# A change to a kernel

A Trainium2 kernel in raw Bass. Each change is traced through the code before it is run; then its result is given, and at the end why.

## The inputs

From the reference program:

~~~python
D_MODEL = 1024
BATCH = 1
SEQ = 256
DEPTH = 2
N_MIXERS = 2
N_A = (DEPTH + N_MIXERS - 1) // N_MIXERS
N_B = DEPTH // N_MIXERS
RWKV_HEAD = 64
RWKV_HEADS = D_MODEL // RWKV_HEAD
D_DECAY_LORA = max(32, int(round(1.8 * D_MODEL ** 0.5 / 32)) * 32)
D_AAA_LORA = max(32, int(round(1.8 * D_MODEL ** 0.5 / 32)) * 32)
D_MV_LORA = max(32, int(round(1.3 * D_MODEL ** 0.5 / 32)) * 32)
D_GATE_LORA = max(32, int(round(0.6 * D_MODEL ** 0.8 / 32)) * 32)
GN_EPS = RWKV_HEAD * 1e-5
ATT_HEADS = 16
ATT_HEAD_DIM = D_MODEL // ATT_HEADS
KV_LATENT = 128
IDX_HEADS = 8
IDX_DIM = 64
TOPK_MAX = 256
TOPK_DIV = 4
Q_BLOCK = 128
DSA_PROJ = ATT_HEADS * ATT_HEAD_DIM + KV_LATENT + IDX_HEADS * IDX_DIM + IDX_DIM + IDX_HEADS
REL_BUCKETS = 32
REL_MAX_DIST = 128
FFN_HIDDEN = -(-8 * D_MODEL // (3 * 256)) * 256
DEEPNORM_ALPHA = (2 * DEPTH) ** 0.25
DEEPNORM_BETA = (8 * DEPTH) ** -0.25
LN_EPS = 1e-5
DEPTH_2 = 4
N_MIXERS_2 = 3
N_FOX_LAYERS = (DEPTH_2 + 2) // 3
def setup_inputs(seed=0):
    out = dict(first_inputs(seed))
    for name, value in second_inputs(seed + 1).items():
        if name != "x":
            out[name + "_2"] = value
    return out
def setup_inputs(seed=0):
    import zlib
    import numpy as np
    out = dict(_drawn_inputs(seed))
    spreads = {}
    factors = {'rwkv_w1': 5.678,
     'rwkv_w2': 6.048,
     'rwkv_a1': 2.706,
     'rwkv_a2': 2.688,
     'rwkv_k_k': 5.525,
     'rwkv_k_a': 3.451,
     'rwkv_lnx_g': 4.338,
     'rwkv_lnx_b': 4.184,
     'dsa_kv_norm': 6.44,
     'fox_q_gain_2': 8.0,
     'fox_k_gain_2': 8.0,
     'gla_o_gain_2': 4.555,
     'gdn_o_gain_2': 5.702}
    for name, (base, spread) in spreads.items():
        noise = np.random.default_rng([zlib.crc32(name.encode()), seed]).standard_normal(out[name].shape)
        drawn = base * np.exp(spread * noise) if base else spread * noise
        out[name] = jnp.asarray(drawn.astype(out[name].dtype))
    for name, factor in factors.items():
        out[name] = (out[name] * factor).astype(out[name].dtype)
    return out
~~~

## The kernel

This version passes the check below. Parts that the changes do not touch are left out, as marked.

~~~python
from contextlib import ExitStack, contextmanager
import numpy as np
import concourse.bass as bass
from concourse import mybir
F32 = mybir.dt.float32
F32R = mybir.dt.float32r
U32 = mybir.dt.uint32
ALU = mybir.AluOpType
ACT = mybir.ActivationFunctionType
AX_X = mybir.AxisListType.X
P = 128
T = 256
NT = T // P
D = 1024
KD = D // P
COLS = 512
# ... lines 17 to 58 left out
class Core:
# ... lines 60 to 82 left out
        self.ps = ctx.enter_context(nc.psum_tensor("ps", [P, 8, COLS], F32))
# ... lines 84 to 109 left out
        hi = self.hth_at if at_hi is None else at_hi
# ... lines 111 to 115 left out
    def plan(self, name, w, blocks, direct=False):
        ktot = w.shape[0] // P
        job = []
# ... lines 119 to 130 left out
        self.jobs.setdefault(name, []).extend(job)
# ... lines 132 to 158 left out
    def split_lo(self, dve, hi, lo, c):
# ... lines 160 to 163 left out
        self.nc.vector.tensor_tensor(lo[:, s, 0:c["nk"], 0:c["width"]], self.raw[:, c["slot"], 0:c["nk"], 0:c["width"]],
                                     hi[:, s, 0:c["nk"], 0:c["width"]].bitcast(F32), ALU.subtract).then_inc(self.lo_done, 1)
    def keep_warm(self, n, bank=3, moving=None):
# ... lines 167 to 169 left out
    def products(self, c, j, t, hi, lo, xh, xl, out, start, stop):
        nc, s, w, k, tok = self.nc, c["idx"] % NSPL, c["width"], c["k0"] + j, slice(t * P, t * P + P)
        nc.tensor.matmul(out(t)[:, 0:w], xh[:, k, tok], hi[:, s, j, 0:w], start=start, stop=False)
        nc.tensor.matmul(out(t)[:, 0:w], xh[:, k, tok], lo[:, s, j, 0:w], start=False, stop=False)
        return nc.tensor.matmul(out(t)[:, 0:w], xl[:, k, tok], hi[:, s, j, 0:w], start=False, stop=stop)
    def mm_block(self, pe, blk, hi, lo, xh, xl, out, ready=None, stop=True, between=None):
        for i, c in enumerate(blk):
            pe.wait_ge(self.lo_done, c["idx"] + 1)
            for t in range(NT):
                if ready is not None:
                    ready(t, c["k0"] + c["nk"])
                for j in range(c["nk"]):
                    r = self.products(c, j, t, hi, lo, xh, xl, out, c is blk[0] and j == 0,
                                      stop and c is blk[-1] and j == c["nk"] - 1)
            r.then_inc(self.used, 1)
            if between is not None:
                between(i)
    def mm_tiles(self, pe, blk, hi, lo, xh, xl, out, tail, tile0=None, ready=None, between=None):
        head, tail = blk[:len(blk) - tail], blk[len(blk) - tail:]
        self.mm_block(pe, head, hi, lo, xh, xl, out, ready, stop=False)
        for t in range(NT):
            for i, c in enumerate(tail):
# ... lines 192 to 195 left out
                for j in range(c["nk"]):
                    end = c is tail[-1] and j == c["nk"] - 1
                    r = self.products(c, j, t, hi, lo, xh, xl, out, not head and i == 0 and j == 0, end)
# ... lines 199 to 202 left out
                    if between is not None:
                        between(t, i, j)
# ... lines 205 to 208 left out
        def sem(what):
            if what not in sems:
                sems[what] = nc.alloc_semaphore(f"{name}_{what}", num=self.numbers.pop(0))
            return sems[what]
# ... lines 213 to 221 left out
        self.eng, self.sem, self.n = eng, sem, 0
# ... lines 223 to 233 left out
class Ada:
    def __init__(self, core, at, items, sums, turn, turn_at=0):
        self.core, self.items = core, items
        self.sums = core.ps[:, sums, :]
        self.turned = core.ps[:, turn, turn_at:turn_at + 4 * len(items)]
        self.part = [core.place("ada_part", [P, COLS], at + 2048 * i) for i in range(min(2, len(items)))]
    def pe_sums(self, pe, sem, n):
        core = self.core
# ... lines 242 to 244 left out
        for c in core.mod[l, b]:
            pe.wait_ge(core.wsem[c["slot"]], core.landed(c))
            for j in range(c["nk"]):
                k = c["k0"] + j
                r = core.nc.tensor.matmul(self.sums[32 * j:32 * j + 32, :], core.condz[:, k, :],
                                          core.raw[:, c["slot"], j, :], start=(k < KG), stop=(k >= KG))
            r.then_inc(core.direct, 1)
    def pe_turn(self, pe, sem, n):
        core = self.core
        pe.wait_ge(sem("ada_part"), n + 1)
        for j in range(COLS // P):
            r = core.nc.tensor.matmul(self.turned[:, 4 * n + j:4 * n + j + 1], self.part[n % 2][:, j * P:j * P + P],
                                      core.c("ones")[:, 0:1], start=True, stop=True)
        r.then_inc(sem("ada_turn"), 1)
    def act_part(self, act, sem, n):
        core = self.core
# ... lines 261 to 264 left out
        core.nc.scalar.copy(self.part[n % 2][:, :], self.sums).then_inc(sem("ada_part"), 1)
    def dve_cols(self, dve, sem):
        core, nb = self.core, COLS // P
# ... lines 268 to 270 left out
        while n < len(self.items):
# ... lines 272 to 276 left out
            core.nc.vector.scalar_tensor_tensor(core.modc[:, l, nb * b:nb * b + w], self.turned[:, nb * n:nb * n + w], one(b),
# ... lines 278 to 283 left out
    nc, a, ps = core.nc, core.a, core.ps
# ... lines 285 to 362 left out
class Splits:
    def __init__(self, core, names, ahead=None):
        self.core = core
        self.hi, self.lo = core.split_rings()
        self.chunks = [c for name in names for blk in core.jobs[name] for c in blk]
        taken = core.ahead.pop(names[0], 0)
        if taken:
            self.hi, self.lo = core.rings
        core.rings = self.hi, self.lo
# ... lines 372 to 384 left out
    def dve(self, dve, n):
        while self.done["dve"] < min(n, len(self.chunks)):
            self.core.split_lo(dve, self.hi, self.lo, self.chunks[self.done["dve"]])
# ... lines 388 to 390 left out
class Turned:
    def __init__(self, core, split, src):
        self.core, self.split, self.src = core, split, src
        self.hi, self.lo = core.act_pair()
    def pe(self, pe, sem):
        nc, ps = self.core.nc, self.core.ps
# ... lines 397 to 409 left out
    def dve(self, dve, sem):
        for b in range(KD // 2):
# ... lines 412 to 415 left out
            self.core.nc.vector.tensor_tensor(self.lo[:, two, :], halves(self.core.ps[:, 4 + b, :]), self.hi[:, two, :].bitcast(F32),
# ... lines 417 to 419 left out
    def between(self, pe, sem):
        return None
class Out:
    def __init__(self, core, tag, split, name, src, base=0, gate=None, tmp=None):
        self.core, self.tag, self.split, self.src, self.base, self.gate, self.tmp = core, tag, split, src, base, gate, tmp
        self.job = core.jobs[name]
        self.e0, self.e1 = split.last(self.job[0]), split.last(self.job[1])
    def s(self, sem, what):
        return sem(f"{self.tag}_{what}")
    def bank(self, n, t):
        return 2 * ((self.base + n) % 2) + t
    def pe(self, pe, sem, between=None):
        core, s, y = self.core, self.split, self.src
        y.pe(pe, sem)
        core.mm_block(pe, self.job[0], s.hi, s.lo, y.hi, y.lo, lambda t: core.ps[:, self.bank(0, t), :], y.ready(pe, sem), between=y.between(pe, sem))
# ... lines 435 to 441 left out
        core.mm_tiles(pe, self.job[1], s.hi, s.lo, y.hi, y.lo, lambda t: core.ps[:, self.bank(1, t), :], 2, self.s(sem, "tile0"), None, between)
# ... lines 443 to 450 left out
    def dve(self, dve, sem):
        self.src.dve(dve, sem)
        self.split.dve(dve, self.e0 + 3)
        dve.wait_ge(self.core.used, self.job[0][-1]["idx"] + 1)
# ... lines 455 to 458 left out
        core, nc = self.core, self.core.nc
# ... lines 460 to 467 left out
    def tile(self, dve, sem, t):
        if t == 0:
            dve.wait_ge(self.s(sem, "tile0"), 1)
        else:
            dve.wait_ge(self.core.used, self.job[1][-1]["idx"] + 1)
        self.residual(dve, sem, 1, t)
class Norm:
    def __init__(self, core, tag, out, name, at):
        self.core, self.tag, self.out, self.job, self.split = core, tag, out, core.jobs[name], out.split
        self.hi, self.lo = core.act_pair()
        self.first = out.split.first(self.job[0])
        st = core.place("nstat", [P, 64], at)
# ... lines 480 to 490 left out
    def turn(self, pe, sem, src, t):
        core, nc, ps = self.core, self.core.nc, self.core.ps
        for h in range(2):
            for j in range(4):
                k = 4 * h + j
                r = nc.tensor.transpose(ps[:, 4 + 2 * t + h, j * P:j * P + P], src[:, t, k * P:k * P + P], core.c("ident"))
            r.then_inc(self.s(sem, "turn"), 1)
    def block(self, pe, sem, between):
        core, s = self.core, self.split
        core.mm_tiles(pe, self.job[0], s.hi, s.lo, self.hi, self.lo, lambda t: core.ps[:, self.out.bank(0, t), :], 2, None,
                      lambda t, k: pe.wait_ge(self.s(sem, "xlo"), 2 * t + k // 4), between)
    def bank(self, t, h, j):
        return self.core.ps[:, 4 + 2 * t + h, j * P:j * P + P]
    def scaled_high(self, act, sem, scale, t, h):
        act.wait_ge(self.s(sem, "turn"), 2 * t + h + 1)
# ... lines 506 to 509 left out
    def scaled_low(self, dve, sem, scale, t, h):
        dve.wait_ge(self.s(sem, "xhi"), 2 * t + h + 1)
        for j in range(4):
            k, tok = 4 * h + j, slice(t * P, t * P + P)
            r = self.core.nc.vector.scalar_tensor_tensor(self.lo[:, k, tok], self.bank(t, h, j), scale[:, k:k + 1], self.hi[:, k, tok].bitcast(F32),
# ... lines 515 to 529 left out
    def squares(self, act, sem):
        for t in range(NT):
            act.wait_ge(self.xdone(sem), NT + t + 1)
            self.core.nc.scalar.activation(self.dump[:, t, :], self.core.x[:, t, :], ACT.Square, accum_out=self.ss[:, t:t + 1]).then_inc(self.s(sem, "ss"), 1)
# ... lines 534 to 582 left out
class LnRms(Norm):
    def __init__(self, core, tag, out, name, ln, scale, at, after):
        super().__init__(core, tag, out, name, at + 8192)
        self.ln, self.scale, self.after = ln, scale, after
# ... lines 587 to 593 left out
    def pe(self, pe, sem):
        def between(t, i, j):
# ... lines 596 to 602 left out
        self.block(pe, sem, between)
    def act(self, act, sem):
# ... lines 605 to 609 left out
        for t in range(NT):
            self.core.nc.scalar.activation(self.dump[:, t, :], self.core.x[:, t, :], ACT.Square, accum_out=self.ss[:, t:t + 1]).then_inc(self.s(sem, "ss"), 1)
# ... lines 612 to 638 left out
class Ln(Norm):
    def __init__(self, core, tag, out, name, ln, mod, at, after=None):
        super().__init__(core, tag, out, name, at + 16384)
        self.ln, self.mod, self.after = ln, mod, after
# ... lines 643 to 651 left out
    def pe(self, pe, sem):
        def between(t, i, j):
# ... lines 654 to 660 left out
        self.block(pe, sem, between)
    def high(self, act, sem, t, h):
        nc, tok, four = self.core.nc, slice(t * P, t * P + P), slice(4 * h, 4 * h + 4)
        act.wait_ge(self.s(sem, "turn"), 2 * t + h + 1)
# ... lines 665 to 670 left out
    def low(self, dve, sem, t, h):
        tok, four = slice(t * P, t * P + P), slice(4 * h, 4 * h + 4)
        dve.wait_ge(self.s(sem, "xhi"), 2 * t + h + 1)
        self.core.nc.vector.tensor_tensor(self.lo[:, four, tok], self.full[:, four, tok], self.hi[:, four, tok].bitcast(F32),
# ... lines 675 to 690 left out
        nc, core = self.core.nc, self.core
# ... lines 692 to 709 left out
        nc, core = self.core.nc, self.core
# ... lines 711 to 723 left out
class Rest:
    def __init__(self, core, norm, dst, side, scaled, silu=None):
        self.core, self.norm, self.dst, self.side, self.scaled, self.silu = core, norm, dst, side, scaled, silu
        self.split, self.job = norm.split, norm.job
    def run(self, who, n, eng, sem):
        if (who, n) in self.side:
            self.side[who, n](eng, sem)
    def bank(self, n, t):
        return self.norm.out.bank(n, t)
    def pe(self, pe, sem):
        core, s, x = self.core, self.split, self.norm
        x.pe(pe, sem)
        self.run("pe", 0, pe, sem)
# ... lines 737 to 743 stand in the diff
        if self.scaled:
            act.wait_ge(self.norm.s(sem, "rms"), 1)
        at = 0
        for n, blk in enumerate(self.job):
            w = blk[0]["width"]
            plain = w if self.silu is None else max(0, min(w, self.silu - at))
            self.split.act(act, self.split.last(blk) + NSPL)
            act.wait_ge(self.core.used, blk[-1]["idx"] + 1)
            for t in range(NT):
                scale = self.norm.rs[:, t:t + 1] if self.scaled else 1.0
# ... lines 754 to 759 left out
            self.run("act", n, act, sem)
            at += w
    def dve(self, dve, sem):
        self.norm.dve(dve, sem)
        for n, blk in enumerate(self.job):
            self.split.dve(dve, self.split.last(blk) + NSPL)
            self.run("dve", n, dve, sem)
    def pool(self, pool, sem):
        self.norm.pool(pool, sem)
        self.run("pool", 0, pool, sem)
class Gated:
    def __init__(self, core, norm, gh, gl, at):
        self.core, self.norm, self.hi, self.lo = core, norm, gh, gl
        self.split, self.job, self.nb = norm.split, norm.job, len(norm.job)
        self.act_s = core.place("ffn_s", [P, 2, NT, T], at)
        self.h_s = core.place("ffn_h", [P, 2, NT, T], at + 4096)
    def bank(self, n, t):
        return self.core.ps[:, self.norm.out.bank(n, t), :]
    def turn(self, pe, sem, n):
        pe.wait_ge(sem("h"), NT * (n + 1))
        if n >= 2:
            pe.wait_ge(sem("glo"), n - 1)
        for j in range(2):
            for t in range(NT):
                r = self.core.nc.tensor.transpose(self.core.ps[:, 4 + n % 2, j * T + t * P:j * T + t * P + P],
                                                  self.h_s[:, n % 2, t, j * P:j * P + P], self.core.c("ident"))
        r.then_inc(sem("hturn"), 1)
    def pe(self, pe, sem):
        core, s, x = self.core, self.split, self.norm
        x.pe(pe, sem)
        for n in range(1, self.nb):
            if n >= 2:
                pe.wait_ge(sem("h"), NT * (n - 1))
            core.mm_block(pe, self.job[n], s.hi, s.lo, x.hi, x.lo, lambda t: self.bank(n, t))
            self.turn(pe, sem, n - 1)
        pe.wait_ge(sem("h"), NT * (self.nb - 1))
    def between(self, pe, sem):
# ... lines 797 to 799 left out
    def act(self, act, sem):
        nc, at = self.core.nc, self.split.first(self.job[0])
# ... lines 802 to 804 left out
        self.norm.act(act, sem)
        for n in range(self.nb):
            self.split.act(act, at + 2 * n + 4)
            act.wait_ge(self.core.used, self.job[n][-1]["idx"] + 1)
# ... lines 809 to 816 left out
    def dve(self, dve, sem):
        nc, at = self.core.nc, self.split.first(self.job[0])
        def low(n):
            dve.wait_ge(sem("ghi"), n + 1)
            nc.vector.tensor_tensor(self.lo[:, 2 * n:2 * n + 2, :], halves(self.core.ps[:, 4 + n % 2, :]),
                                    self.hi[:, 2 * n:2 * n + 2, :].bitcast(F32), ALU.subtract).then_inc(sem("glo"), 1)
        self.norm.dve(dve, sem)
# ... lines 824 to 838 left out
class Tiles:
    def __init__(self, core, src, banks):
        self.core, self.src, self.banks = core, src, banks
        self.hi, self.lo = core.act_pair()
    def turn(self, pe, sem, t):
        core, nc, ps = self.core, self.core.nc, self.core.ps
        for h in range(2):
            for j in range(4):
                k = 4 * h + j
                r = nc.tensor.transpose(ps[:, self.banks[t] + h, j * P:j * P + P], self.src[:, t, k * P:k * P + P], core.c("ident"))
            r.then_inc(sem("y_turn"), 1)
    def four(self, x, t, h):
        return x[:, 4 * h:4 * h + 4, t * P:t * P + P]
    def bank(self, t, h):
        return self.core.ps[:, self.banks[t] + h, :].rearrange("p (k t) -> p k t", t=P)
# ... lines 854 to 856 left out
    def low(self, dve, sem, t, h):
        dve.wait_ge(sem("y_hi"), 2 * t + h + 1)
        self.core.nc.vector.tensor_tensor(self.four(self.lo, t, h), self.bank(t, h), self.four(self.hi, t, h).bitcast(F32),
                                          ALU.subtract).then_inc(sem("y_lo"), 1)
class OutTiles(Out):
    def __init__(self, core, split, name, y):
        super().__init__(core, "y", split, name, y)
        self.list = [c for blk in self.job for c in blk]
    def bank(self, n, t):
        return 2 * (1 - t) + n % 2
    def part(self, pe, sem, m, t):
        core, s, c, y = self.core, self.split, self.list[m], self.src
# ... lines 869 to 871 left out
        for j in range(KG):
            r = core.products(c, j, t, s.hi, s.lo, y.hi, y.lo, lambda t: core.ps[:, self.bank(m // 2, t), :],
# ... lines 874 to 878 left out
    def pe(self, pe, sem, between=None):
# ... lines 880 to 898 left out
def stage_seam(core, before, name, scale, at, dst, side, silu=None, ahead=None):
# ... lines 900 to 906 left out
    body = Rest(core, Rms(core, "m", out, name, scale, at), dst, side, True, silu)
    with core.stage(f"{prev}_{name}") as (block, sem):
        @block.sync
        def _(sp):
            core.issue(sp, out.job[-1][-1]["g"] + 1)
            sp.wait_ge(sem("y_turn"), 4)
            body.run("sync", 0, sp, sem)
            core.issue(sp, body.job[-1][-1]["g"] + 1 + NRAW)
# ... lines 915 to 934 left out
def stage_ffn(core, l, before, name, dst, side, scale=None, at=None, silu=None, ahead=None, bias=None):
# ... lines 936 to 944 left out
    back = Out(core, "z", split, f"ffn_out{l}", Gated(core, ln, gh, gl, gy), 1, (l, GT2), tmp)
    if scale is None:
        norm = Ln(core, "n", back, name, (l, 1), (l + 1, SH1, SC1), lead, ln)
    else:
        norm = LnRms(core, "n", back, name, (l, 1), scale, at, ln)
    body = Rest(core, norm, dst, side, scale is not None, silu)
    with core.stage(f"{prev}_{name}") as (block, sem):
        @block.sync
        def _(sp):
            core.issue(sp, out.job[-1][-1]["g"] + 1)
            sp.wait_ge(sem("y_turn"), KD // 2)
            ln.sync(sp, sem)
            core.issue(sp, back.job[0][0]["g"] + 1)
            norm.sync(sp, sem)
            core.issue(sp, body.job[0][0]["g"] + 1 + NRAW)
            sp.wait_ge(core.used, back.job[-1][-1]["idx"] + 1)
            if bias is not None:
                BiasTable(core).fetch(sp, sem, bias)
            body.run("sync", 0, sp, sem)
            core.issue(sp, body.job[-1][-1]["g"] + 1 + NRAW)
# ... lines 965 to 979 left out
def stage_last(core, before):
# ... lines 981 to 983 left out
    core.at_end = True
    with core.stage("last") as (block, sem):
        @block.sync
        def _(sp):
            dst = core.a["out"].rearrange("a (i p) d -> p (a i) d", p=P)
            core.issue(sp, out.job[-1][-1]["g"] + 1)
# ... lines 990 to 1020 left out
def stage_rwkv_in(core, m, h, dx, xs, low_w):
    nc, a, ps = core.nc, core.a, core.ps
    w1, a1, g1 = low_w
    job = [blk for n in "rkv" for blk in core.jobs[f"rwkv_{n}"]]
    chunks = [c for blk in job for c in blk]
    per = len(chunks) // 3
    used = lambda n: chunks[n]["idx"] + 1
    hi, lo = core.split_rings()
    xh, xl = core.act_pair()
    part = [slice(q * KG, q * KG + KG) for q in range(2)]
    with core.stage("rwkv_in") as (block, sem):
# ... lines 1032 to 1056 left out
        def _(pe):
            core.keep_warm(12, 3, core.x[:, 0, 0:COLS])
            for n, blk in enumerate(job):
# ... lines 1060 to 1062 left out
                core.mm_block(pe, blk, hi, lo, xh, xl, lambda t: ps[:, 2 * (n % 2) + t, :], ready)
# ... lines 1064 to 1077 left out
        def _(dve):
# ... lines 1079 to 1091 left out
            steps(lambda c: core.split_lo(dve, hi, lo, c), lambda n: None, operand, mixed)
            mixed(3)
def stage_rwkv_lora(core, m, w, h, dx, xs, low_w, at, items):
    nc, a, ps = core.nc, core.a, core.ps
    w1, a1, g1 = low_w
    kk, rows, st = w["kk"], w["rows"], w["st"]
# ... lines 1098 to 1202 left out
def stage_rwkv_prepare(core, m, w, items):
    nc, a, ps = core.nc, core.a, core.ps
# ... lines 1205 to 1208 left out
    with core.stage("rwkv_prepare") as (block, sem):
# ... lines 1210 to 1213 left out
        def _(pe):
# ... lines 1215 to 1220 left out
            pe.wait_ge(sem("exps"), 2)
# ... lines 1222 to 1225 left out
            pe.wait_ge(sem("exps"), 3)
# ... lines 1227 to 1230 left out
        def _(act):
            act.wait_ge(sem("cum"), 2)
            for t in range(NT):
# ... lines 1234 to 1236 left out
                nc.scalar.activation(ep[:, t, :], c_in, ACT.Exp).then_inc(sem("exps"), 1)
                nc.scalar.activation(en[:, t, :], c_in, ACT.Exp, scale=-1.0).then_inc(sem("exps"), 1)
                nc.scalar.activation(ex[:, t, :], c_ex, ACT.Exp).then_inc(sem("exps"), 1)
# ... lines 1240 to 1248 left out
        def _(dve):
# ... lines 1250 to 1253 left out
            for t in range(NT):
                dve.wait_ge(sem("exps"), 3 * t + 3)
# ... lines 1256 to 1261 left out
class MidMemory:
    def __init__(self, core, m, w):
# ... lines 1264 to 1266 left out
        self.turned = core.place("turned", [P, 2 * NT, KD, 2, P], at)
# ... lines 1268 to 1280 left out
def stage_rwkv_mid(core, m, w, items):
    nc, ps = core.nc, core.ps
    mm = MidMemory(core, m, w)
    gram, turned, kgram, low, up, state = mm.gram, mm.turned, mm.kgram, mm.low, mm.up, mm.state
# ... lines 1285 to 1295 left out
    half = lambda r_: slice(r_ * COLS, r_ * COLS + COLS)
# ... lines 1297 to 1299 left out
    with core.stage("rwkv_mid") as (block, sem):
# ... lines 1301 to 1308 left out
        def _(pe):
# ... lines 1310 to 1318 left out
            def turn(u):
                t, p = units[u]
                if u >= 2:
                    pe.wait_ge(sem("turned"), u - 1)
                for i, src in enumerate((w["kk"], m.r, m.a, m.k)):
                    r = nc.tensor.transpose(ps[:, u % 2, i * P:i * P + P], src[:, t, p * P:p * P + P], core.c("ident"))
                r.then_inc(sem("turn"), 1)
            def grams(u, i, done):
                t, p = units[u]
                for x in range(2):
                    ch = slice(64 * x, 64 * x + 64)
                    r = nc.tensor.matmul(ps[:, pair_bank(u) + x, i * T:i * T + T], turned[ch, 2 + t, p, i, :],
                                         turned[ch, 1 - t, p, :, :].rearrange("p a t -> p (a t)"), start=True, stop=True)
                r.then_inc(sem(done), 1)
            def b_grams(u):
                pe.wait_ge(sem("turned"), u + 1)
# ... lines 1335 to 1476 left out
        def _(act):
# ... lines 1478 to 1499 left out
            def square(q):
# ... lines 1501 to 1504 left out
                nc.scalar.activation(mm.square[:, r_, :], Y[:, t, half(r_)], ACT.Square).then_inc(sem("square"), 1)
            for u, (t, p) in enumerate(units):
                act.wait_ge(sem("turn"), u + 1)
                nc.scalar.copy(turned[:, slots(t), p, :, :].rearrange("p i a t -> p i (a t)"),
                               ps[:, u % 2, :].rearrange("p (i t) -> p i t", i=2)).then_inc(sem("turned"), 1)
# ... lines 1510 to 1573 left out
        def _(dve):
# ... lines 1575 to 1616 left out
            def y(q):
# ... lines 1618 to 1621 left out
                v.tensor_tensor(Y[:, t, half(r_)], Y[:, t, half(r_)], ps[:, r_, :], ALU.add).then_inc(sem("y"), 1)
# ... lines 1623 to 1629 left out
            def right(r_):
                dve.wait_ge(sem("rhs_mm"), r_ + 1)
                v.tensor_tensor(rhs[1][:, half(r_)], rhs[1][:, half(r_)], ps[:, r_, :], ALU.add).then_inc(sem("rhs"), 1)
# ... lines 1633 to 1644 left out
            def gated(q):
# ... lines 1646 to 1653 left out
                v.tensor_tensor(out, out, gl[:, t, half(r_)], ALU.mult).then_inc(sem("out"), 1)
                dve.wait_ge(sem("out"), 3 * q + 2)
                v.tensor_tensor(out, out, bvg[:, t, half(r_)], ALU.add).then_inc(sem("out"), 1)
# ... lines 1657 to 1724 left out
class BiasTable:
    def __init__(self, core):
        self.core = core
# ... lines 1728 to 1737 left out
    def store(self, pool, sem):
        a, gpsimd = self.core.a, self.core.nc.gpsimd
        pool.wait_ge(sem("u"), 1)
        gpsimd.dma_start(a["bias_row"], self.u).then_inc(sem("row"), 16)
        pool.wait_ge(sem("row"), 16)
# ... lines 1743 to 1746 left out
def stage_dsa_prepare(core, w, items):
    nc, a, ps = core.nc, core.a, core.ps
    proj, st, ckv, kdup = w["proj"], w["st"], w["ckv"], w["kdup"]
# ... lines 1750 to 1752 left out
    with core.stage("dsa_prepare") as (block, sem):
# ... lines 1754 to 1776 left out
                r.then_inc(sem("turn"), 1)
# ... lines 1778 to 1780 left out
        def _(act):
            for t in range(NT):
                nc.scalar.activation(ckv[:, t, :], proj[:, t, c_kv:c_kv + LAT], ACT.Square, accum_out=st[:, t:t + 1]).then_inc(sem("ss"), 1)
# ... lines 1784 to 1787 left out
                act.wait_ge(sem("turn"), b + 1)
# ... lines 1789 to 1815 left out
    nc, ps = core.nc, core.ps
# ... lines 1817 to 1883 left out
def stage_dsa_attend(core, w, items):
    nc, ps = core.nc, core.ps
# ... lines 1886 to 1888 left out
    with core.stage("dsa_attend") as (block, sem):
# ... lines 1890 to 1927 left out
                r.then_inc(sem("turn"), 1)
# ... lines 1929 to 1945 left out
        def _(dve):
            def top(n):
# ... lines 1948 to 1952 left out
                    dve.wait_ge(sem("turn"), n - 1)
                for j in range(4):
                    nc.vector.tensor_tensor_reduce(out=lg[:, n % 2, j, 0:nk],
                                                   in0=ps[:, 2 * (n % 2) + j // 2, (j % 2) * T:(j % 2) * T + nk],
                                                   in1=bm[:, n % 2, j, 0:nk], scale=1.0, scalar=-3.0e38,
                                                   op0=ALU.add, op1=ALU.max, accum_out=mx[:, 4 * n + j:4 * n + j + 1]).then_inc(sem("max"), 1)
# ... lines 1959 to 1973 left out
                dve.wait_ge(sem("turn"), n + 1)
# ... lines 1975 to 1984 left out
        def _(act):
            def exps(n):
                t, g = units[n]
                nk = P * (t + 1)
                act.wait_ge(sem("nmax"), n + 1)
                for j in range(4):
                    nc.scalar.activation(lg[:, n % 2, j, 0:nk], lg[:, n % 2, j, 0:nk], ACT.Exp,
                                         bias=mx[:, 32 + 4 * n + j:33 + 4 * n + j],
                                         accum_out=sm[:, 4 * n + j:4 * n + j + 1]).then_inc(sem("exp"), 1)
            exps(0)
            for n in range(len(units)):
                if n + 1 < len(units):
                    exps(n + 1)
# ... lines 1998 to 2037 left out
def fox_sides(core, w, i):
    nc, a, ps = core.nc, core.a, core.ps
    st, sq, gains, fb, lf, tmp = w["st"], w["sq"], w["gains"], w["fb"], w["lf"], w["tmp"]
# ... lines 2041 to 2043 left out
    side = {}
    def on(eng, n):
        def add(fn):
            side[eng, n] = fn
# ... lines 2048 to 2093 left out
    def squares(s):
        def fn(act, sem):
# ... lines 2096 to 2102 left out
            nc.scalar.activation(sq[:, :, :], qk[s], ACT.Square).then_inc(sem("sq"), 1)
        return fn
    def sums(s):
        def fn(dve, sem):
            dve.wait_ge(sem("sq"), s + 1)
            nc.vector.reduce_sum(st[:, 16 * s:16 * s + 16], by_head(sq), axis=AX_X).then_inc(sem("sums"), 1)
            dve.wait_ge(sem("sums"), s + 1)
# ... lines 2110 to 2125 left out
    def norm(s):
        def fn(dve, sem):
# ... lines 2128 to 2130 left out
            nc.vector.tensor_tensor(x, x, bc_in(rn, P), ALU.mult).then_inc(sem("norm"), 1)
        return fn
    def turn(s):
        def fn(pe, sem):
            pe.wait_ge(sem("norm"), s + 1)
            pe.wait_ge(sem("gains"), 2)
            if s:
                pe.wait_ge(sem("qk_out"), KD // 2)
            for b in range(KD // 2):
                for j in range(2):
                    for t in range(NT):
                        k = 2 * b + j
                        r = nc.tensor.transpose(ps[:, 4 + b, j * T + t * P:j * T + t * P + P], qk[s][:, t, k * P:k * P + P], core.c("ident"))
                r.then_inc(sem("qk_turn"), 1)
        return fn
    def turned(s):
# ... lines 2147 to 2154 left out
    for s in range(2):
        side["act", 2 + 2 * s] = squares(s)
        side["dve", 3 + 2 * s] = sums(s)
        side["dve", 4 + 2 * s] = norm(s)
        side["pe", 5 + 2 * s] = turn(s)
        side["act", 5 + 2 * s] = turned(s)
    return side
class FoxMix(Mixer):
    def __init__(self, core, w):
        self.core, self.w = core, w
        self.y = Tiles(core, w["o"], (0, 4))
        self.units = [(t, g) for t in range(NT) for g in range(2)]
    def bank(self, n):
        return (0, 1, 2, 0)[n]
# ... lines 2169 to 2180 left out
    def turn(self, pe, sem, n):
        core, t = self.core, self.units[n][0]
        pe.wait_ge(sem("exp"), 4 * (n + 1))
        if n >= 2:
            pe.wait_ge(sem("pt"), n)
        for b in range(t + 1):
            for j in range(4):
                bank = 4 + n if t == 0 else 4 + b
                r = core.nc.tensor.transpose(core.ps[:, bank, j * P:j * P + P], self.w["lg"][:, n, j, b * P:b * P + P], core.c("ident"))
        r.then_inc(sem("turn"), 1)
# ... lines 2191 to 2222 left out
    def act(self, act, sem, split):
# ... lines 2224 to 2226 left out
        for n, (t, g) in enumerate(self.units):
            act.wait_ge(sem("nmax"), n + 1)
            for j in range(4):
                nk = P * (t + 1)
                nc.scalar.activation(lg[:, n, j, 0:nk], lg[:, n, j, 0:nk], ACT.Exp, bias=mx[:, 16 + 4 * n + j:17 + 4 * n + j],
                                     accum_out=sm[:, 4 * n + j:4 * n + j + 1]).then_inc(sem("exp"), 1)
# ... lines 2233 to 2239 left out
        eng.wait_ge(sem("turn"), n + 1)
        if n >= 2:
            eng.wait_ge(sem("o_mm"), n - 1)
        bank = 4 + n if t == 0 else 4
        copy(pt[:, n % 2, 0:t + 1, :, :].rearrange("p b h t -> p b (h t)"), self.core.ps[:, bank:bank + 1 + t, :]).then_inc(sem("pt"), 1)
    def dve(self, dve, sem, split):
        nc, w = self.core.nc, self.w
        lg, mx, sm, o = w["lg"], w["mx"], w["sm"], w["o"]
        def top(n):
            t, g = self.units[n]
            dve.wait_ge(sem("logits"), n + 1)
            for j in range(4):
                nc.vector.tensor_tensor_reduce(out=lg[:, n, j, 0:P * (t + 1)], in0=self.cell(n, j), in1=w[f"gate{t}"][:, 4 * g + j, :],
                                               scale=1.0, scalar=-3.0e38, op0=ALU.add, op1=ALU.max,
                                               accum_out=mx[:, 4 * n + j:4 * n + j + 1]).then_inc(sem("max"), 1)
# ... lines 2255 to 2282 left out
def fox(core, layer, i, before):
# ... lines 2284 to 2302 left out
    w["sq"] = core.place("sq", [P, NT, D], at)
# ... lines 2304 to 2312 left out
LH = 4
LV = 256
GLA_N = 3 * D + 16
def gla_sides(core, w, i):
    nc, a, ps = core.nc, core.a, core.ps
    q, k, gl, la, tmp = w["q"], w["k"], w["gl"], w["la"], w["tmp"]
    ep, en, qt, kt, glt, up = w["ep"], w["en"], w["qt"], w["kt"], w["glt"], w["up"]
    side = {}
    def on(eng, n):
        def add(fn):
            side[eng, n] = fn
# ... lines 2324 to 2379 left out
    def _(pe, sem):
# ... lines 2381 to 2383 left out
        for h in range(LH):
# ... lines 2385 to 2388 left out
    def _(act, sem):
        for t in range(NT):
            act.wait_ge(sem("cum"), t + 1)
            nc.scalar.activation(ep[:, t, :], ps[:, (4, 7)[t], :], ACT.Exp, scale=1.0 / 16).then_inc(sem("exps"), 1)
            nc.scalar.activation(en[:, t, :], ps[:, (4, 7)[t], :], ACT.Exp, scale=-1.0 / 16).then_inc(sem("exps"), 1)
        act.wait_ge(sem("across"), 1)
        nc.scalar.activation(w["across"][:, :], ps[:, 5, 0:LH], ACT.Exp, scale=1.0 / 16).then_inc(sem("across_e"), 1)
    @on("dve", 4)
    def _(dve, sem):
        dve.wait_ge(sem("taken"), 3 * NT)
        for t in range(NT):
            dve.wait_ge(sem("exps"), 2 * t + 2)
# ... lines 2401 to 2403 left out
    def _(pe, sem):
        pe.wait_ge(sem("fold"), 4)
        pe.wait_ge(sem("across_e"), 1)
        for b in range(LH):
# ... lines 2408 to 2413 left out
    def _(act, sem):
        for b in range(LH):
            act.wait_ge(sem("qk_turn"), b + 1)
            nc.scalar.copy((qt, kt)[b // 2][:, 2 * (b % 2):2 * (b % 2) + 2, :], ps[:, 4 + b, :].rearrange("p (k t) -> p k t", t=T)).then_inc(sem("qk_out"), 1)
    return side
class GlaMix(Mixer):
    def __init__(self, core, w):
        self.core, self.w = core, w
        self.y = Tiles(core, w["o"], (0, 4))
    def values(self, pe, sem, t):
        w = self.w
        for h in range(LH):
# ... lines 2426 to 2430 left out
    def pe(self, pe, sem, out):
        nc, ps, w = self.core.nc, self.core.ps, self.w
        for t in range(NT):
            tok = slice(t * P, t * P + P)
            for h in range(LH):
                r = nc.tensor.matmul(ps[:, t, h * P:h * P + P], w["kt"][:, h, tok], w["qt"][:, h, tok], start=True, stop=True)
            r.then_inc(sem("gram"), 1)
        for h in range(LH):
# ... lines 2439 to 2446 left out
        self.core.keep_warm(4, 6)
        pe.wait_ge(sem("oz"), 2)
        self.y.turn(pe, sem, 0)
        out.part(pe, sem, 0, 0)
        out.part(pe, sem, 1, 0)
        pe.wait_ge(sem("oz"), 4)
        self.y.turn(pe, sem, 1)
        out.part(pe, sem, 2, 0)
    def act(self, act, sem, split):
        nc, ps, w = self.core.nc, self.core.ps, self.w
        def squares(t):
# ... lines 2458 to 2464 stand in the diff
        for t in range(NT):
            for h in range(2):
                self.y.high(act, sem, t, h)
    def dve(self, dve, sem, split):
# ... lines 2469 to 2475 stand in the diff
            dve.wait_ge(sem("gz"), t + 1)
            for c in range(2):
                for h in (2 * c, 2 * c + 1):
                    cols = slice(h * LV, h * LV + LV)
                    r = nc.vector.scalar_tensor_tensor(o[:, t, cols], ps[:, 2 + 2 * t + c, (h % 2) * LV:(h % 2) * LV + LV],
                                                       st[:, 8 + LH * t + h:9 + LH * t + h], z[:, t, cols], ALU.mult, ALU.mult)
                r.then_inc(sem("oz"), 1)
        nc.vector.memset(w["at"][:, :, :, :], 0.0).then_inc(sem("zero"), 1)
        dve.wait_ge(sem("zero"), 1)
        for t in range(NT):
            dve.wait_ge(sem("gram"), t + 1)
            nc.vector.copy_predicated(w["at"][:, t, :, :], bc_out(self.core.c("tri"), LH).bitcast(U32),
# ... lines 2488 to 2492 left out
        for t in range(NT):
            x = z[:, t, :].rearrange("p (h j) -> p h j", j=LV)
            nc.vector.tensor_tensor(x, x, bc_out(w["rows"][:, :], LH), ALU.mult).then_inc(sem("gz"), 1)
# ... lines 2496 to 2504 left out
    def pool(self, pool, sem):
        st = self.w["st"]
        for t in range(NT):
            four = slice(8 + LH * t, 8 + LH * t + LH)
            pool.wait_ge(sem("ms_o"), t + 1)
            self.core.nc.gpsimd.tensor_tensor(st[:, four], st[:, four], self.core.c("mhalf")[:, 0:LH], ALU.pow).then_inc(sem("rstd_o"), 1)
def gla(core, layer, i, before):
# ... lines 2512 to 2526 left out
    for name, shape in (("glt", [33, T]), ("up", [33, COLS]), ("la", [P, NT, COLS]), ("tmp", [P, NT, COLS]), ("ep", [P, NT, COLS]),
                        ("en", [P, NT, COLS]), ("across", [P, LH]), ("qt", [P, LH, T]), ("kt", [P, LH, T])):
# ... lines 2529 to 2535 left out
    for name, shape in (("at", [P, NT, LH, P]), ("state", [P, LH, LV]), ("sq", [P, NT, LH, LV]), ("st", [P, 16])):
# ... lines 2537 to 2544 left out
def gdn_sides(core, w, i):
    nc, ps = core.nc, core.ps
    u, ut, acc = w["u"], w["ut"], w["acc"]
    side = {}
    def turn(pe, sem, c):
        pe.wait_ge(sem("taken"), NT * (c + 2))
        if c:
            pe.wait_ge(sem("ut"), 2 * c)
        for b in range(2):
            for j in range(2):
                for t in range(NT):
                    k = 4 * c + 2 * b + j
                    r = nc.tensor.transpose(ps[:, 4 + b, j * T + t * P:j * T + t * P + P], u[:, t, k * P:k * P + P], core.c("ident"))
            r.then_inc(sem("u_turn"), 1)
    def turned(act, sem, c):
# ... lines 2560 to 2564 left out
    def conv(dve, sem, c):
# ... lines 2566 to 2568 left out
        if c >= 2:
            dve.wait_ge(sem("back"), 2 * (c - 1))
# ... lines 2571 to 2584 left out
    def back(pe, sem, c):
        pe.wait_ge(sem("silu"), c + 1)
        if c == 0:
            pe.wait_ge(sem("gc"), 4)
        if c:
            pe.wait_ge(sem("back"), 2 * c)
        for b in range(2):
            for j in range(2):
                for t in range(NT):
                    r = nc.tensor.transpose(ps[:, 6 + b, t * T + j * P:t * T + j * P + P], acc[:, c % 2, 2 * b + j, t * P:t * P + P], core.c("ident"))
            r.then_inc(sem("turn_back"), 1)
    def backed(act, sem, c):
        for b in range(2):
            act.wait_ge(sem("turn_back"), 2 * c + b + 1)
            at = (2 * c + b) * T
            nc.scalar.copy(u[:, :, at:at + T], ps[:, 6 + b, :].rearrange("p (i d) -> p i d", d=T)).then_inc(sem("back"), 1)
    def step(eng, c, first, last):
        def fn(e, sem):
            if c > 0 and last[0] is silu:
                silu(e, sem, c - 1)
            if c < 2:
                first(e, sem, c)
            if c > 0:
                last[-1](e, sem, c - 1)
        return fn
    def also(eng, n, fn):
        before = side.get((eng, n))
        def both(e, sem):
            if before is not None:
                before(e, sem)
# ... lines 2615 to 2621 stand in the diff
    a, ab, st, g, sc, vec, sq = core.a, w["ab"], w["st"], w["g"], w["sc"], w["vec"], w["sq"]
    am, qk, rows = w["am"], w["qk"], w["row_bc"]
    small = lambda at: ps[:, 7, at:at + NT * VH].rearrange("p (i h) -> p i h", h=VH)
    by_head = lambda x: x.rearrange("p (h j) -> p h j", j=P)
    def vectors(sp, sem):
        sp.dma_start(vec[:, 0, :], a["gdn_a_log_2"][i:i + 1, :].broadcast_to([P, VH])).then_inc(sem("vec"), 16)
        sp.dma_start(vec[:, 1, :], a["gdn_dt_bias_2"][i:i + 1, :].broadcast_to([P, VH])).then_inc(sem("vec"), 16)
        sp.dma_start(w["rows"][:, :], a["gdn_o_gain_2"][i:i + 1, :].broadcast_to([P, P])).then_inc(sem("gain"), 16)
    def softplus(dve, sem):
        v = nc.vector
# ... lines 2632 to 2663 left out
            nc.tensor.matmul(ps[:, 7, 16 + 8 * t:24 + 8 * t], core.c("after"), g[:, t, :], start=True, stop=True)
# ... lines 2665 to 2677 left out
    def spread(pool, sem):
# ... lines 2679 to 2685 left out
        src = bass.AP(tensor=a["gate_rows"].tensor, offset=0, ap=[[0, P], [T, VH], [1, T]])
        nc.gpsimd.dma_start(rows[:, :, :], src).then_inc(sem("row_in"), 16)
        pool.wait_ge(sem("row_in"), 16)
        for t in range(NT):
            add(am[:, VH * t:VH * t + VH, :], rows[:, :, t * P:t * P + P], bc_out(core.c("strict"), VH), ALU.add).then_inc(sem("row"), 1)
        for t in range(NT):
            add(qk[:, VH * t:VH * t + VH, :], rows[:, :, t * P:t * P + P], bc_out(core.c("incl_t"), VH), ALU.subtract).then_inc(sem("row"), 1)
        pool.wait_ge(sem("gain"), 16)
        pool.wait_ge(sem("qk_ms"), 1)
        add(st[:, 16:32], st[:, 16:32], core.c("mhalf")[:, 0:16], ALU.pow).then_inc(sem("rn"), 1)
        for t in range(NT):
# ... lines 2697 to 2707 stand in the diff
                    if turned:
                        r = nc.scalar.activation(qk[:, n, :], qk[:, n, :], ACT.Exp, scale=-1.0, bias=w["ngc"][:, t, h:h + 1])
                    else:
                        r = nc.scalar.activation(am[:, n, :], am[:, n, :], ACT.Exp, bias=w["gc"][:, t, h:h + 1])
                    r.then_inc(sem("dec_t" if turned else "dec"), 1)
        return fn
    def squares(act, sem):
        act.wait_ge(sem("back"), 4)
        for t in range(NT):
            nc.scalar.activation(sq[:, t, :], u[:, t, 0:2 * QH * P], ACT.Square).then_inc(sem("sq"), 1)
    def sums(dve, sem):
        dve.wait_ge(sem("sq"), 2)
        nc.vector.reduce_sum(st[:, 0:16], sq[:, :, :].rearrange("p i (h j) -> p (i h) j", j=P), axis=AX_X).then_inc(sem("sums"), 1)
        dve.wait_ge(sem("sums"), 1)
        nc.vector.tensor_scalar(st[:, 16:32], st[:, 0:16], RMS_EPS, None, ALU.add).then_inc(sem("qk_ms"), 1)
    def norm(dve, sem):
        dve.wait_ge(sem("rn"), 1)
        for t in range(NT):
            for s_ in range(2):
                x = by_head(u[:, t, s_ * QH * P:(s_ + 1) * QH * P])
                nc.vector.scalar_tensor_tensor(x, x, float(P ** -0.5) if s_ == 0 else 1.0,
                                               bc_in(st[:, 16 + 8 * t + 4 * s_:20 + 8 * t + 4 * s_], P), ALU.mult, ALU.mult).then_inc(sem("norm"), 1)
    side["sync", 0] = vectors
    side["pool", 0] = spread
    also("dve", 0, softplus)
    also("act", 0, logs)
    also("dve", 1, gate)
    before = side["pe", 2]
    side["pe", 2] = lambda pe, sem: (cums(pe, sem), before(pe, sem))
    first = side["act", 2]
# ... lines 2738 to 2747 stand in the diff
        def put(name, shape):
            nonlocal at
            t = core.place(name, shape, at)
            at += -(-int(np.prod(shape[1:])) * 4 // 32) * 32
            return t
        self.qkt = put("qkt", [P, 2 * QH, T])
        self.kdec = put("kdec", [P, VH, P])
        self.up = put("up", [P, NT * VH, P])
        self.ut = core.place("ut", [P, VH, T + 3], at)
        assert at + VH * (T + 3) * 4 <= core.s1 - 16384
# ... lines 2758 to 2776 left out
class GdnMix(Mixer):
    def __init__(self, core, w, at):
        self.core, self.w, self.mm = core, w, GdnMemory(core, at)
        self.y = Tiles(core, w["o"], (0, 4))
    def pe(self, pe, sem, out):
        core, nc, ps, w, mm = self.core, self.core.nc, self.core.ps, self.w, self.mm
# ... lines 2783 to 2785 left out
        def turn(s, t, bank):
            for h in range(QH):
                c0 = (s * QH + h) * P
                r = nc.tensor.transpose(ps[:, bank, h * P:h * P + P], u[:, t, c0:c0 + P], core.c("ident"))
            r.then_inc(sem("g_turn"), 1)
# ... lines 2791 to 2943 left out
    def act(self, act, sem, split):
        core, nc, ps, w, mm = self.core, self.core.nc, self.core.ps, self.w, self.mm
        heads = lambda x: x.rearrange("p (h j) -> p h j", j=P)
        half = lambda c: slice(c * COLS, c * COLS + COLS)
# ... lines 2948 to 2994 left out
        def squares(t):
            for c in range(2):
                act.wait_ge(sem("g_o" if t else "g_o_mm"), c + 1)
                src = w["o"][:, 1, half(c)] if t else ps[:, 4 + c, :]
                nc.scalar.activation(w["sq"][:, t, half(c)], src, ACT.Square).then_inc(sem("g_sq"), 1)
# ... lines 3000 to 3022 left out
    def dve(self, dve, sem, split):
        core, nc, ps, w, mm = self.core, self.core.nc, self.core.ps, self.w, self.mm
        heads = lambda x: x.rearrange("p (h j) -> p h j", j=P)
        half = lambda c: slice(c * COLS, c * COLS + COLS)
        by_pair = lambda x, t: x[:, VH * t:VH * t + VH, :].rearrange("p (h r) j -> p h r j", r=2)
        heads8 = lambda b: ps[:, b, :].rearrange("p (i c) -> p i c", c=64)
        am, up, low, z, o, st = w["am"], mm.up, mm.low, w["z"], w["o"], w["st"]
# ... lines 3030 to 3081 left out
        def root(t):
            dve.wait_ge(sem("g_sq"), 2 * t + 2)
            v.reduce_sum(st[:, 8 * t:8 * t + 8], heads(w["sq"][:, t, :]), axis=AX_X).then_inc(sem("g_total"), 1)
# ... lines 3085 to 3119 left out
        for c in range(2):
            dve.wait_ge(sem("g_o_mm"), c + 3)
            v.tensor_tensor(heads(o[:, 1, half(c)]), heads(ps[:, 2 + c, :]), mm.qs[:, 4 * c:4 * c + 4, :], ALU.add).then_inc(sem("g_o"), 1)
# ... lines 3123 to 3129 left out
        core, nc, ps, w, mm = self.core, self.core.nc, self.core.ps, self.w, self.mm
        heads = lambda x: x.rearrange("p (h j) -> p h j", j=P)
        by_pair = lambda x, t: x[:, VH * t:VH * t + VH, :].rearrange("p (h r) j -> p h r j", r=2)
        qk, up, u, z, st = w["qk"], mm.up, w["u"], w["z"], w["st"]
# ... lines 3134 to 3154 left out
def gdn(core, layer, i, before):
# ... lines 3156 to 3184 left out
    w["row_bc"], w["sq"] = core.place("row_bc", [P, VH, T], at), core.place("sq", [P, NT, D], at + 8192)
    stage_seam(core, before, f"gdn_in{i}", scale, at, dst, gdn_sides(core, w, i))
    w["sq"] = w["am"].rearrange("p (i h) j -> p i (h j)", i=NT)
# ... lines 3188 to 3199 left out
        core.mod[l, b] = core.jobs[f"ada{l}"][-1]
# ... lines 3201 to 3223 left out
        core = Core(nc, a, ctx)
# ... lines 3225 to 3227 left out
        before = rwkv(core, first, later)
        before = dsa(core, last, before)
# ... lines 3230 to 3257 left out
~~~

## The check

Each version is built for the chip and then run in the instruction-level simulator with its race detector on. The run must end, and the outputs must be finite and agree with the reference within bounds. A version can fail by a data race, a semaphore race, a deadlock, NaN or inf, wrong values, a read of memory that it has not written, or a refusal by the build. The simulator fills memory that was never written with NaN and refuses most reads of bytes that still belong to an earlier tile. The race detector takes semaphore waits and drains, with what follows from them, as order. Queue order serves between TensorE's matmuls and transposes, except in the row-tile case below; on another engine it does not order a compute instruction's write after an earlier compute instruction's read, whatever the distance. It also counts as data races, when nothing orders them, two engines on one PSUM bank and 32-partition quadrant, reads included; two matmuls from different row tiles of one tiling mode into one bank and quadrant; and two Pool instructions in which different Q7 cores both read or both write the same 16 partitions, the cores being counted from each operand's start partition. A wait on an engine's compute instruction covers its earlier compute instructions. Most reads of SBUF or PSUM bytes last written under another tensor's name are refused, padding included.

## Change 1, to the kernel above

~~~diff
--- before.py
+++ after.py
@@ -737,7 +737,8 @@
         for n in range(1, len(self.job)):
             if n >= 2:
                 pe.wait_ge(sem("taken"), NT * (n - 1))
-            core.mm_block(pe, self.job[n], s.hi, s.lo, x.hi, x.lo, lambda t: core.ps[:, self.bank(n, t), :])
+            core.mm_block(pe, self.job[n], s.hi, s.lo, x.hi, x.lo, lambda t: core.ps[:, self.bank(n, t), :],
+                          between=lambda i: self.run("pe half", n, pe, sem) if i == 0 else None)
             self.run("pe", n, pe, sem)
     def act(self, act, sem):
         self.norm.act(act, sem)
@@ -2458,7 +2459,7 @@
             act.wait_ge(sem("o_mm"), t + 1)
             for h in range(LH):
                 nc.scalar.activation(w["sq"][:, t, h, :], ps[:, 2 + 2 * t + h // 2, (h % 2) * LV:(h % 2) * LV + LV], ACT.Square,
-                                     accum_out=w["st"][:, LH * t + h:LH * t + h + 1]).then_inc(sem("sq"), 1)
+                                     accum_out=w["st"][:, LH * t + h:LH * t + h + 1]).then_inc(sem("sq_o"), 1)
         split.act(act, 3)
         squares(0)
         squares(1)
@@ -2469,7 +2470,7 @@
         nc, ps, w = self.core.nc, self.core.ps, self.w
         st, z, o = w["st"], w["z"], w["o"]
         def mean(t):
-            dve.wait_ge(sem("sq"), LH * (t + 1))
+            dve.wait_ge(sem("sq_o"), LH * (t + 1))
             nc.vector.tensor_scalar(st[:, 8 + LH * t:8 + LH * t + LH], st[:, LH * t:LH * t + LH], 1.0 / LV, RMS_EPS, ALU.mult, ALU.add).then_inc(sem("ms_o"), 1)
         def scaled(t):
             dve.wait_ge(sem("rstd_o"), t + 1)
@@ -2615,7 +2616,9 @@
             fn(e, sem)
         side[eng, n] = both
     for c in range(3):
-        side["pe", c + 2] = step("pe", c, turn, (back,))
+        if c < 2:
+            side["pe", c + 2] = lambda pe, sem, c=c: turn(pe, sem, c)
+            side["pe half", c + 4] = lambda pe, sem, c=c: back(pe, sem, c)
         side["act", c + 2] = step("act", c, turned, (silu, backed))
         if c < 2:
             side["dve", c + 2] = lambda dve, sem, c=c: conv(dve, sem, c)
@@ -2697,11 +2700,9 @@
             pool.wait_ge(sem("dec"), VH * t + VH)
             x = am[:, VH * t:VH * t + VH, :]
             add(x, x, bc_in(w["nbeta"][:, t, :], P), ALU.mult).then_inc(sem("decay"), 1)
-    def exps(turned):
+    def exps(turned, tiles):
         def fn(act, sem):
-            if not turned:
-                act.wait_ge(sem("row"), 2)
-            for t in range(NT):
+            for t in tiles:
                 act.wait_ge(sem("row"), 2 * turned + t + 1)
                 for h in range(VH):
                     n = VH * t + h
@@ -2738,10 +2739,11 @@
     side["act", 2] = lambda act, sem: (decays(act, sem), first(act, sem))
     also("dve", 3, cut)
     also("act", 4, squares)
-    also("act", 4, exps(False))
-    also("dve", 5, sums)
-    also("act", 5, exps(True))
-    also("dve", 6, norm)
+    also("act", 4, exps(False, (0,)))
+    also("dve", 4, sums)
+    also("act", 5, exps(False, (1,)))
+    also("act", 5, exps(True, (0, 1)))
+    also("dve", 5, norm)
     return side
 class GdnMemory:
     def __init__(self, core, at):
~~~

### Trace

1. The hunks in order.
 - `Rest.pe`: `mm_block` gets `between`, which runs side key `("pe half", n)` after chunk 0 of block n.
 - `GlaMix.act`: the squares now increment `sq_o` instead of `sq`.
 - `GlaMix.dve`: `mean` waits on `sq_o`.
 - `gdn_sides` loop: `turn(0)` and `turn(1)` sit at pe 2 and 3. `back(0)` and `back(1)` move to "pe half" 4 and 5, from the ends of blocks 3 and 4 (banks 6 and 7, `turn_back`).
 - `exps(turned, tiles)`: the extra `row` wait of 2 goes, and the tile loop is a parameter (`am`, `qk`, `dec`, `dec_t`).
 - Placement: untransposed tile 0 is at act 4, tile 1 at act 5, transposed tiles at act 5. `sums` moves from dve 5 to 4, `norm` from dve 6 to 5 (`sq`, `st`, `u`).

2. Does the callback fire once, with the right n? `mm_block` ends each chunk with `r.then_inc(self.used, 1)` and then `between(i)`. The lambda is called inside the same trip of `for n in range(1, len(self.job))`, so n is 4 during block 4. Only i=0 runs it. `run` tests `if (who, n) in self.side`, so other stages issue nothing. Key 5 needs at least six blocks. The earlier code hung `norm` on dve 6, and its run loop passes over the same job, so at least seven blocks exist. The default `c=c` fixes c in both lambdas. The later wrapper `before = side["pe", 2]` picks up `turn(0)` after `cums`, as before.

3. Does a transpose in mid-block harm the open accumulation? Block 4 accumulates in `bank(4, t)`, which is `2 * ((base + n) % 2) + t`, or `2 * (1 - t) + n % 2` for an `OutTiles`; both give banks 0 to 3. `back` writes `ps[:, 6 + b, ...]`, banks 6 and 7. The Trainium skill's PSUM page says a `first_mm` clears bits of its own 2 KiB bank only, so the partial sums in 0 to 3 keep theirs. Chunk 1 continues with `start=False`.

4. Can PE, Activation and Vector stop one another around `back(0)`?
 - Activation at n=3, after taking block 3: `step` with c=1 gives `silu(0)`, `turned(1)`, `backed(0)`. `backed(0)` waits `turn_back` 1 and 2.
 - PE after block 3 runs `turn(1)` (`taken` 6, `ut` 2), then block 4, which waits `taken` ≥ NT*(4-1)=6. Blocks 0 to 2 give 6 and block 3 makes 8.
 - Chunk 0 of block 4 waits `lo_done`. Vector ran `split.dve(dve, split.last(blk) + NSPL)` at n=3 before its side; Activation likewise with `split.act`. The body of `last` is left out; as a last index or as an end count the target reaches chunk 0 of block 4 for a ring of two or more slots.
 - `back(0)` waits `silu` ≥ 1, which precedes `backed(0)` in Activation's program, and `gc` ≥ 4, which the earlier position at the end of block 3 already waited for.
 - Vector's `conv(1)` may hold at n=3 for `turned(1)`; that needs only `turn(1)`, already issued. No cycle here.

5. The same for `back(1)`.
 - Activation at n=4 does its split, takes block 4 (`taken` = 10), then `silu(1)`, `backed(1)` waiting `turn_back` 3 and 4, `squares`, and exps of tile 0.
 - PE block 5 waits `taken` ≥ 8, met. Chunk 0 of block 5 is split at n=4 on both engines before their sides. `back(1)` waits `silu` ≥ 2 and `back` ≥ 2; the latter comes from `backed(0)`, finished at act 3.
 - Vector at n=4 splits and then holds in `sums` on `sq` ≥ 2. That needs `backed(1)`, which needs only chunk 0 of block 5. So the new early hold releases itself; later splits follow. No cycle.

6. Are banks 6 and 7 free when `back` writes them? Bank 7 also holds the `cums` results at `ps[:, 7, 16 + 8 * t...]`. `back(0)` waits `gc` ≥ 4, and its `silu` wait covers Activation's `decays` at act 2, which precede. It now runs later than before in PE's program and behind the same waits, so it is still ordered behind every earlier reader that it was ordered behind before. `back(1)` overwrites what `backed(0)` reads; `pe.wait_ge(sem("back"), 2)` closes that. The body of `cut` is left out, and no verdict is drawn from it.

7. Why rename `sq`? The seam waits `sem("y_turn")`, which `Tiles.turn` increments from the mixer, so the mixer and the gdn sides share one stage's semaphores. `GlaMix` makes NT*LH = 8 increments; with a shared name, `sums` waiting for 2 would be met by them. Previously `sums` at dve 5 came after splits of block-6 chunks whose high parts Activation makes after `squares`; at dve 4 that cover is lost. After the rename, `sq` in this stage gets 2 increments from the gdn `squares` and `sums` waits 2. Is `sq_o` consistent? Tile 0 gives 4, tile 1 gives 8; `mean` waits 4 and 8. Both counts meet. One more semaphore is allocated from `self.numbers`; the size of that list is left out, so no total can be formed.

8. Is exps tile 0 ordered with Pool? Pool adds into `am` tile 0 (`row` 1), tile 1 (`row` 2), then `qk` tiles (`row` 3, 4). `exps(False, (0,))` waits 2*0+0+1 = 1 and touches n=0..7 only, which that first add wrote. Tile 1 at act 5 waits 2 and touches 8..15. Transposed tiles wait 3 and 4. The removed wait of 2 therefore protected nothing that tile 0 reads: the second add writes `am[:, 8:16, :]`. All `row` increments come from Pool, one queue that the TensorE page describes as strict FIFO per core, with completion, by the GPSIMD page, joined over all eight cores.

9. Does Pool still advance? After the rows it waits `gain`, then `qk_ms` ≥ 1 (dve 4), raises `rn`, then waits `dec` ≥ 8 (act 4) and ≥ 16 (act 5). Neither Activation's exps nor its squares wait on `rn` or `decay`. Pool's multiply of tile 0 of `am` overlaps Activation's tile 1 only at disjoint rows. `norm` at dve 5 waits `rn`, which depends on dve 4, earlier in the same queue. This closes with no loop.

10. Does the earlier `norm` overwrite `u` under a reader? It rewrites columns 0 to 1023 of `u`. Activation's `squares` reads them; the chain `sq` ≥ 2, `sums`, `qk_ms`, `rn` orders the write after both reads. `backed` writes of columns 0 to 1023 end before `squares` through `back` ≥ 4. PE's `turn(1)` reads are behind `turned(1)`, `conv(1)`, `silu(1)` and `back(1)`. The scalars `st[:, 16:32]` are written by Pool before `rn`. Within Vector, `sums` to `tensor_scalar` has its own wait on `sums`. Other readers of `st` in left-out lines are not assumed.

11. Is any operand new? None: the same transposes, activations and reductions are issued on the same tiles, and `sq` is still `placed` at `at + 8192`, past the 8192 bytes of `row_bc`. No unwritten byte is read early: `reduce_sum` reads both tiles only after `sq` reaches 2.

12. Weighing: the riskiest new access is `sums` at dve 4 reading `sq`, together with the Activation hold on `backed`. The first is closed by `dve.wait_ge(sem("sq"), 2)` now that Gla counts on `sq_o`; the second by block 5's first chunk being split before the sides run. What remains is unseen code: `cut`, the semaphore list, the body of `split.last`. The forecast is that the version passes.

Verdict before the run: it passes the check (chance of passing: 89 in 100).

### Result

The version passed the check. It also gave the right result on a Trainium2 chip.

## Why change 1 passed

A near version read memory that it had not written, or went out of bounds:

~~~text
RuntimeError: Attempt to read data for sbuf tensor sq_193_9471 (id: 205) accessed memory that's potentially conflicting with
  - squares_199_9477 (line 105, 
~~~

From that version to this one:

~~~diff
--- before.py
+++ after.py
@@ -2460,5 +2460,5 @@
             for h in range(LH):
                 nc.scalar.activation(w["sq"][:, t, h, :], ps[:, 2 + 2 * t + h // 2, (h % 2) * LV:(h % 2) * LV + LV], ACT.Square,
-                                     accum_out=w["st"][:, LH * t + h:LH * t + h + 1]).then_inc(sem("sq"), 1)
+                                     accum_out=w["st"][:, LH * t + h:LH * t + h + 1]).then_inc(sem("sq_o"), 1)
         split.act(act, 3)
         squares(0)
@@ -2471,5 +2471,5 @@
         st, z, o = w["st"], w["z"], w["o"]
         def mean(t):
-            dve.wait_ge(sem("sq"), LH * (t + 1))
+            dve.wait_ge(sem("sq_o"), LH * (t + 1))
             nc.vector.tensor_scalar(st[:, 8 + LH * t:8 + LH * t + LH], st[:, LH * t:LH * t + LH], 1.0 / LV, RMS_EPS, ALU.mult, ALU.add).then_inc(sem("ms_o"), 1)
         def scaled(t):
~~~

The easiest place to break is `sums`, moved from dve 5 to dve 4. Its only guard on `w["sq"]` is `dve.wait_ge(sem("sq"), 2)`. A seam stage carries both the mixer and the side functions, so where `GlaMix` precedes gdn both draw names from one table.

In the near version `GlaMix.act` also incremented `sq`, NT*LH = 8 times, before the side `squares` added its 2. The wait for 2 was already met, and `reduce_sum` could read `sq` before `squares` wrote it. The message fits: a read of tensor `sq` hit bytes that conflict with another tensor, `squares`. That `sums` was the reader is likely; the message does not name the instruction.

With `sq_o` on both the increment and the wait in `mean` (4, then 8), only the gdn `squares` raises `sq` in that stage, and 2 means both tiles are written.

The old kernel had the shared name too. There, likely, the split before dve 5 waited for high parts that Activation makes at n=5, after `squares` at act 4; the split bodies are left out. The rule is the semaphore count in the code plus the check's refusal of bytes held under another name.

The trace in hindsight. The forecast was right. Step 7 decided it: it counted the 8 `GlaMix` increments against the wait for 2, named the cover lost by moving `sums` to dve 4, and rested the pass on the rename. The near version's message bears this out. Step 4 and step 5 rested on the left-out body of `last` for the split targets, and step 7 on the unprinted split code and the length of `self.numbers`. The result settles that the extra semaphore fits, that `back` inside the block does not deadlock, and that banks 6 and 7, with the unseen `cut`, raise no race.

To carry over. When a consumer is moved earlier in a stage that shares semaphore names between parts, count every increment of the awaited name by every part, and look for an unrelated later wait that had hidden a collision.
